# Adaptive-norm block with mLSTM heads and stick-breaking attention heads

A Trainium2 kernel in raw Bass, and a series of changes to it. Each change is traced through the code, then its result is given.

The kernel runs in stages, each with its own SBUF and PSUM buffers and semaphores. In `stage_project` sync loads weights into `wraw` and input chunks into `hraw`, and both are split into a high part (`whi`, `hhi`, made by scalar copies) and a low part (`wlo`, `hlo`, made by subtraction), so that three matmuls per `k` give a near-fp32 product in one of eight PSUM banks. Scalar and vector engines evacuate the banks and sync stores the results, ordered by `full`, `free`, `ready` and `st_a`; `h_hi` and `h_lo` count the chunk splits, `w_hi` and `w_lo` the weight splits. In `stage_attend` the scalar engine turns scores into `keep`, the vector engine scans them into `prod`, and the tensor engine transposes and weighs the results, with counters per step. The class `Count` works out the thresholds inside a `Fori` from the trip register.

## The inputs

The reference program's inputs, by name, type and shape:

~~~text
x: float32 [1, 4096, 1024]
c: float32 [1, 1024]
w_ada: float32 [1024, 3072]
b_ada: float32 [3072]
g_pre: float32 [1024]
w_in: float32 [1024, 4616]
b_igate: float32 [4]
b_fgate: float32 [4]
conv_w: float32 [4, 1024]
conv_b: float32 [1024]
g_ml_head: float32 [4, 128]
w_out: float32 [1024, 1024]
g_post: float32 [1024]
~~~

## The kernel

This version passes the check below. Parts that the changes do not touch are left out, as marked.

~~~python
import concourse.bass as bass
from concourse import mybir
from contextlib import ExitStack
F32 = mybir.dt.float32
F32R = mybir.dt.float32r
BF16 = mybir.dt.bfloat16
ALU = mybir.AluOpType
ACT = mybir.ActivationFunctionType
P = 128
D = 1024
S = 4096
KT = D // P
CH = 512
NCH = S // CH
TPC = CH // P
NT = S // P
MH, MD = 4, 128
SH, SD = 8, 64
EPS = 1e-6
K_SCALE = float(MD) ** -0.5
Z_SCALE = float(SD) ** -0.5
BIG = 1.0e30
C_QK, C_V, C_O, C_Z, C_G = 0, 1024, 1536, 2048, 2560
C_SQ, C_SK, C_SV, C_SZ = 2568, 3080, 3592, 4104
class Count:
    def __init__(self, start=0):
        self.now, self.reg, self.per = start, None, 0
    def enter(self, reg, per):
        self.first, self.reg, self.per = self.now, reg, per
    def leave(self, trips):
        assert self.now - self.first == self.per, (self.now - self.first, self.per)
        self.now, self.reg = self.first + self.per * trips, None
    def value(self, more=0):
        if self.reg is None or not self.per:
            return self.now + more
        return self.reg * self.per + (self.now + more)
    def up(self, k=1):
        self.now += k
        return self.value()
def identity(pool, tile, sem, n):
    pool.memset(tile, 0.0).then_inc(sem, 1)
    pool.wait_ge(sem, n + 1)
    pool.affine_select(out=tile, in_=tile, compare_op=ALU.not_equal, fill=1.0, base=0,
                       pattern=[[-1, P]], channel_multiplier=1).then_inc(sem, 1)
def stage_norm(nc, x, c, w_ada, b_ada, g_pre, g_post, hT_d, gg_d):
    NB = 3 * D // CH
    with ExitStack() as ctx:
        sb = lambda n, s, d=F32: ctx.enter_context(nc.sbuf_tensor("n_" + n, s, d))
        ps = lambda n, s, d=F32: ctx.enter_context(nc.psum_tensor("n_" + n, s, d))
        sem = lambda n: ctx.enter_context(nc.semaphore("n_" + n))
# ... lines 51 to 81 left out
            def pair(i, ahead):
                for p in range(2):
                    if ahead:
                        sp.wait_ge(xn_ready, 2 * TPC * i + TPC * (p + 1))
                        sp.dma_start(xt[:, p], x_v[2 * i + (2 + p)]).then_inc(x_in[p], 16)
                    sp.wait_ge(a_evac, KT * i + KT // 2 * (p + 2))
                    sp.wait_ge(v_evac, KT * i + KT // 2 * (p + 2))
                    sp.dma_start(hT_d[2 * i + p], hout[:]).then_inc(h_out, 16)
# ... lines 90 to 99 left out
        def _(pool):
            identity(pool, ident[:], id_ready, 0)
            pool.memset(one[:], 1.0).then_inc(id_ready, 1)
# ... lines 103 to 166 left out
        def _(pe):
# ... lines 168 to 180 left out
            with pe.Fori(0, NCH // 2) as i:
                for p in range(2):
                    pe.wait_ge(xn_ready, 2 * TPC * i + TPC * (p + 1))
                    for k in range(KT):
                        pe.wait_ge(a_evac if k % 2 == 0 else v_evac, KT * i + KT // 2 * p + k // 2 + 1)
# ... lines 186 to 188 left out
CONV, SPLIT, VO, ZV, GATED = range(5)
GROUPS = [
# ... lines 191 to 196 left out
def stage_project(nc, w_in, b_igate, b_fgate, conv_w, conv_b, g_ml, hT_d, out):
    NG = len(GROUPS)
    W = 1024
    with ExitStack() as ctx:
        sb = lambda n, s, d=F32: ctx.enter_context(nc.sbuf_tensor("p_" + n, s, d))
        ps = lambda n, s, d=F32: ctx.enter_context(nc.psum_tensor("p_" + n, s, d))
        sem = lambda n: ctx.enter_context(nc.semaphore("p_" + n))
# ... lines 204 to 226 left out
        def banks(kind):
            return 5 if kind == GATED else 8
        def uses(kind, s):
            return sum(b % 4 == s for b in range(banks(kind)))
        def by_ready(kind, b):
            return kind in (CONV, SPLIT) or (kind == ZV and b % 2 == 0)
        def ready_uses(kind, s):
            return sum(b % 4 == s and by_ready(kind, b) for b in range(banks(kind)))
        def low_uses(kind, s):
            return uses(kind, s) if kind == SPLIT else 0
        def enter(cs, i, pers):
            for c, per in zip(cs, pers):
                c.enter(i, per)
        def leave(cs):
            for c in cs:
                c.leave(NCH // 2)
        @block.sync
        def _(sp):
# ... lines 245 to 250 left out
            def load_w(cols):
                at = 0
                for c0, w in cols:
                    sp.dma_start(wraw[:, :, at:at + w], w_in[:, c0:c0 + w].rearrange("(k p) n -> p k n", p=P)).then_inc(w_ld, 16)
                    at += w
# ... lines 256 to 260 left out
            def place(kind, b, n, low=False):
                if kind == CONV:
                    return qk_v[b // 4][n, :, :, b % 4, :]
                if kind == SPLIT:
                    return ch_v[("sq", "sk")[b // 4] + ("l" if low else "h")][n, b % 4]
                if kind in (VO, ZV):
                    return nat_v[(("v", "so") if kind == VO else ("szg", "sbv"))[b % 2]][n, b // 2]
                return ch_v["sbz"][n, b] if b < 4 else g_v[n]
            sp.dma_start(hraw[:], h_v[0]).then_inc(h_in, 16)
            load_w(GROUPS[0][1])
            rdy, freed, stored, stored_low = ([Count() for _ in range(4)], [Count(1) for _ in range(8)],
                                              [Count(1) for _ in range(4)], [Count(1) for _ in range(4)])
            h_split = Count()
            for g, (kind, _) in enumerate(GROUPS):
                if g + 1 < NG:
                    sp.wait_ge(w_hi, KT * (g + 1))
                    sp.wait_ge(w_lo, KT * (g + 1))
                    load_w(GROUPS[g + 1][1])
                with sp.Fori(0, NCH // 2) as i:
# ... lines 280 to 284 left out
                    for p in range(2):
                        sp.wait_ge(h_lo, h_split.up())
                        sp.dma_start(hraw[:], h_v[2 * i + (p + 1)]).then_inc(h_in, 16)
                        for b in range(banks(kind)):
                            s = b % 4
# ... lines 290 to 295 left out
                            if by_ready(kind, b):
                                sp.wait_ge(ready[s], rdy[s].up())
                            else:
                                sp.wait_ge(free[b], freed[b].value())
                            sp.dma_start(place(kind, b, 2 * i + p), tile).then_inc(st_a[s], 16)
                            if kind == SPLIT:
                                stored_low[s].up()
                                sp.wait_ge(free[b], freed[b].value())
                                sp.dma_start(place(kind, b, 2 * i + p, True), ob[:, s]).then_inc(st_b[s], 16)
                    leave(rdy + freed + stored + stored_low + [h_split])
            for s in range(4):
                sp.wait_ge(st_a[s], 16 * stored[s].now)
                sp.wait_ge(st_b[s], 16 * stored_low[s].now)
        @block.tensor
        def _(pe):
            for b in range(8):
                pe.sem_inc(full[b], 1)
            got = Count()
            bank_free = [Count() for _ in range(8)]
            for g, (kind, _) in enumerate(GROUPS):
                pe.wait_ge(w_hi, KT * (g + 1))
                pe.wait_ge(w_lo, KT * (g + 1))
                with pe.Fori(0, NCH // 2) as i:
                    got.enter(i, 2)
                    enter(bank_free, i, [2 * (b < banks(kind)) for b in range(8)])
                    for p in range(2):
                        n = got.up()
                        pe.wait_ge(h_hi, n)
                        pe.wait_ge(h_lo, n)
                        for b in range(banks(kind)):
                            pe.wait_ge(free[b], bank_free[b].up())
                            for k in range(KT):
                                if kind in (VO, ZV):
                                    t, c = slice((b // 2) * P, (b // 2 + 1) * P), slice((b % 2) * CH, (b % 2 + 1) * CH)
                                    dst = bank[b][:]
                                    hl = [(hhi[:, p, k, t], whi[:, k, c]), (hhi[:, p, k, t], wlo[:, k, c]), (hlo[:, p, k, t], whi[:, k, c])]
                                else:
                                    m = 8 if b >= 4 and kind == GATED else P
                                    c = slice(b * P, b * P + m)
                                    dst = bank[b][0:m, :]
                                    hl = [(whi[:, k, c], hhi[:, p, k]), (whi[:, k, c], hlo[:, p, k]), (wlo[:, k, c], hhi[:, p, k])]
                                for q, (stationary, moving) in enumerate(hl):
                                    last = pe.matmul(dst, stationary, moving, start=(k == 0 and q == 0), stop=(k == KT - 1 and q == 2))
                            last.then_inc(full[b], 1)
                    leave(bank_free + [got])
        @block.gpsimd
        def _(pool):
            pool.memset(vh[:], 0.0).then_inc(zero_ready, 1)
            pool.wait_ge(zero_ready, 1)
            for q in range(2):
                pool.dma_start(out["sbv"][0:1, q * 256:(q + 1) * 256], vh[0:1, :]).then_inc(zero_out, 16)
            pool.wait_ge(zero_out, 32)
            pool.wait_ge(h_hi, 1)
            pool.tensor_tensor(hlo[:, 0], hraw[:], hhi[:, 0].bitcast(F32), ALU.subtract).then_inc(h_lo, 1)
            got, vin, vstep, vout = Count(1), Count(), Count(), Count()
            def hold(semaphore, value):
                pool.wait_ge(semaphore, value)
                pool.sem_inc(pool_held, 1)
            for g, (kind, _) in enumerate(GROUPS):
                dv = g in (2, 3)
                if g == 2:
                    for s in range(4):
                        pool.wait_ge(st_a[s], 16 * (2 * 2 * NCH + 1))
                with pool.Fori(0, NCH // 2) as i:
                    enter([got, vin, vstep, vout], i, [2, 256 * dv, 24 * dv, 256 * dv])
                    for p in range(2):
                        pool.wait_ge(h_hi, got.up())
                        pool.tensor_tensor(hlo[:, 1 - p], hraw[:], hhi[:, 1 - p].bitcast(F32), ALU.subtract).then_inc(h_lo, 1)
                        if not dv:
                            continue
                        for e in range(2):
                            row = 16 * P * (g - 2) + (4 * i + (2 * p + e)) * P
                            for q in range(2):
                                cols = slice(q * 256, (q + 1) * 256)
                                pool.dma_start(va[:], out["sbv"][bass.ds(row, P), cols]).then_inc(dv_in, 16)
                                pool.dma_start(vb[:], out["sbv"][bass.ds(row + 1, P), cols]).then_inc(dv_in, 16)
                                pool.wait_ge(dv_in, vin.up(32))
                                pool.tensor_tensor(va[:], va[:], vb[:], ALU.subtract).then_inc(dv_step, 1)
                                hold(dv_step, vstep.up())
                                pool.tensor_copy(vh[:].bitcast(F32R), va[:]).then_inc(dv_step, 1)
                                pool.wait_ge(dv_step, vstep.up())
                                pool.tensor_tensor(vb[:].bitcast(F32R), va[:], vh[:], ALU.subtract).then_inc(dv_step, 1)
                                hold(dv_step, vstep.up())
                                dst = out["dw"][4 * q:4 * q + 4, 4 * (g - 2) + i, :, 2 * p + e, :].rearrange("h p e -> p h e")
# ... lines 380 to 382 left out
                    leave([got, vin, vstep, vout])
            pool.wait_ge(dv_out, vout.now)
        @block.scalar
        def _(act):
            act.wait_ge(h_in, 16)
            act.copy(hhi[:, 0], hraw[:]).then_inc(h_hi, 1)
            for b in range(8):
                act.sem_inc(free[b], 1)
# ... lines 391 to 393 left out
            for g, (kind, cols) in enumerate(GROUPS):
                width = sum(w for _, w in cols)
                act.wait_ge(w_ld, wl.up(16 * len(cols)))
                if g:
                    last_bank = banks(GROUPS[g - 1][0]) - 1
                    act.wait_ge(full[last_bank], fulls[last_bank].value())
                for k in range(KT):
                    act.copy(whi[:, k, 0:width], wraw[:, k, 0:width]).then_inc(w_hi, 1)
                with act.Fori(0, NCH // 2) as i:
                    conv = kind == CONV
# ... lines 404 to 407 left out
                    for p in range(2):
                        n = got.up()
                        act.wait_ge(h_in, 16 * n)
                        last_bank = banks(kind) - 1
                        act.wait_ge(full[last_bank], fulls[last_bank].value())
                        act.copy(hhi[:, 1 - p], hraw[:]).then_inc(h_hi, 1)
                        def conv_gate(b):
                            act.wait_ge(conv_done, cdone.up())
                            act.activation(ob[:, b % 4], y[:, b % 2], ACT.Sigmoid).then_inc(sig_step, 1)
                        for b in range(banks(kind)):
                            s = b % 4
                            act.wait_ge(full[b], fulls[b].up())
                            if kind == CONV:
                                act.copy(u[:, b % 2, 3:], bank[b][:]).then_inc(u_ready, 1)
                                if b:
                                    conv_gate(b - 1)
                            elif kind == SPLIT:
                                other = (b + 4) % 8
                                act.wait_ge(free[other], freed[other].value())
                                act.wait_ge(st_a[s], 16 * slot[s].up())
                                act.copy(oa[:, s].bitcast(F32R), bank[b][:]).then_inc(ready[s], 1)
                            elif kind == VO and b % 2:
                                act.wait_ge(st_a[s], 16 * slot[s].up())
                                act.activation(oa[:, s], bank[b][:], ACT.Sigmoid).then_inc(free[b], 1)
                            elif (kind == ZV and b % 2 == 0) or (kind == GATED and b < 4):
                                act.wait_ge(st_a[s], 16 * slot[s].up())
                                act.activation(ob[:, s], bank[b][:], ACT.Sigmoid).then_inc(sig_step, 1)
                            else:
                                slot[s].up()
                            freed[b].up()
                        if kind == CONV:
                            conv_gate(7)
                            for b in range(8):
                                slot[b % 4].up()
                    leave([got, cdone] + fulls + slot + freed)
        @block.vector
        def _(dve):
            for s in range(4):
                dve.sem_inc(st_a[s], 16)
                dve.sem_inc(st_b[s], 16)
            dve.memset(tail[:], 0.0).then_inc(conv_step, 1)
            dve.wait_ge(conv_step, 1)
            dve.wait_ge(small_in, 80)
            fulls, slot, slot_b = [Count(1) for _ in range(8)], [Count() for _ in range(4)], [Count() for _ in range(4)]
            rdy, freed, ur, cs, sg = [Count() for _ in range(4)], [Count(1) for _ in range(8)], Count(), Count(1), Count()
            for g, (kind, cols) in enumerate(GROUPS):
                width = sum(w for _, w in cols)
                for k in range(KT):
                    dve.wait_ge(w_hi, KT * g + k + 1)
                    dve.tensor_tensor(wlo[:, k, 0:width], wraw[:, k, 0:width], whi[:, k, 0:width].bitcast(F32),
                                      ALU.subtract).then_inc(w_lo, 1)
                with dve.Fori(0, NCH // 2) as i:
                    conv = kind == CONV
                    gated = {CONV: 8, ZV: 4, GATED: 4}.get(kind, 0)
                    enter([ur, cs, sg], i, [16 * conv, 64 * conv, 2 * gated])
                    enter(freed, i, [2 * (b < banks(kind)) for b in range(8)])
                    enter(fulls, i, [2 * (b < banks(kind)) for b in range(8)])
                    enter(slot, i, [2 * uses(kind, s) for s in range(4)])
                    enter(slot_b, i, [2 * low_uses(kind, s) for s in range(4)])
                    enter(rdy, i, [2 * ready_uses(kind, s) for s in range(4)])
                    for p in range(2):
                        def conv_out(b):
                            s = b % 4
                            dve.wait_ge(sig_step, sg.up())
                            dve.wait_ge(st_a[s], 16 * slot[s].up())
                            dve.scalar_tensor_tensor(out=oa[:, s], in0=y[:, b % 2], scalar=1.0 if b < 4 else K_SCALE,
                                                     in1=ob[:, s], op0=ALU.mult, op1=ALU.mult).then_inc(ready[s], 1)
                        for b in range(banks(kind)):
                            s = b % 4
                            if kind == CONV:
                                fulls[b].up()
                                rdy[s].up()
                                uu, yy = u[:, b % 2], y[:, b % 2]
                                dve.wait_ge(u_ready, ur.up())
                                dve.wait_ge(free[b], freed[b].value())
                                dve.tensor_copy(uu[:, 0:3], tail[:, b]).then_inc(conv_step, 1)
                                dve.wait_ge(conv_step, cs.up())
                                dve.tensor_copy(tail[:, b], uu[:, CH:CH + 3]).then_inc(free[b], 1)
                                freed[b].up()
                                dve.tensor_scalar(yy, uu[:, 0:CH], cw[:, 0, b:b + 1], cb[:, b:b + 1], ALU.mult, ALU.add).then_inc(conv_step, 1)
                                for j in range(1, 4):
                                    dve.wait_ge(conv_step, cs.up())
                                    dve.scalar_tensor_tensor(out=yy, in0=uu[:, j:j + CH], scalar=cw[:, j, b:b + 1], in1=yy,
                                                             op0=ALU.mult, op1=ALU.add).then_inc(conv_step if j < 3 else conv_done, 1)
                                if b:
                                    conv_out(b - 1)
                                continue
                            dve.wait_ge(full[b], fulls[b].up())
                            freed[b].up()
                            if by_ready(kind, b):
                                rdy[s].up()
                            if kind == SPLIT:
                                slot[s].up()
                                dve.wait_ge(ready[s], rdy[s].value())
                                dve.wait_ge(st_b[s], 16 * slot_b[s].up())
                                dve.tensor_tensor(ob[:, s].bitcast(F32R), bank[b][:], oa[:, s], ALU.subtract).then_inc(free[b], 1)
                            elif (kind == ZV and b % 2 == 0) or (kind == GATED and b < 4):
                                dve.wait_ge(sig_step, sg.up())
                                dve.wait_ge(st_a[s], 16 * slot[s].up())
                                if kind == ZV:
                                    dve.wait_ge(ready[(s + 2) % 4], rdy[(s + 2) % 4].value())
                                    dve.tensor_tensor(y[:, 0], bank[b][:], ob[:, s], ALU.mult).then_inc(free[b], 1)
                                    dve.wait_ge(free[b], freed[b].value())
                                    dve.tensor_tensor(oa[:, s], y[:, 0], gml[:], ALU.mult).then_inc(ready[s], 1)
                                else:
                                    dve.tensor_tensor(oa[:, s], bank[b][:], ob[:, s], ALU.mult).then_inc(free[b], 1)
                            elif kind == GATED:
                                dve.wait_ge(st_a[s], 16 * slot[s].up())
                                dve.tensor_scalar(oa[0:8, s], bank[b][0:8, :], gbias[:], None, ALU.add).then_inc(free[b], 1)
                            elif kind == VO and b % 2:
                                slot[s].up()
                            else:
                                dve.wait_ge(st_a[s], 16 * slot[s].up())
                                dve.tensor_copy(oa[:, s], bank[b][:]).then_inc(free[b], 1)
                        if kind == CONV:
                            conv_out(7)
                    leave([ur, cs, sg] + fulls + freed + slot + slot_b + rdy)
def stage_gates(nc, d, cols):
    with ExitStack() as ctx:
        sb = lambda n, s, dt=F32: ctx.enter_context(nc.sbuf_tensor("g_" + n, s, dt))
        ps = lambda n, s, dt=F32: ctx.enter_context(nc.psum_tensor("g_" + n, s, dt))
        sem = lambda n: ctx.enter_context(nc.semaphore("g_" + n))
        ig, fg, soft, logf, b, u, m, carry, keep = (sb(n, [MH, S]) for n in
            ("ig", "fg", "soft", "logf", "b", "u", "m", "carry", "keep"))
        ends = sb("ends", [MH, 2, NT])
        mprev, mlast = cols["mprev"], sb("mlast", [P, MH, NT])
        xw, xs, xe = (sb(n, [P, NT, MH]) for n in ("xw", "xs", "xe"))
        mcol = sb("mcol", [P, NT, MH])
        ident = sb("ident", [P, P])
        tr = [ps(f"tr{k}", [P, NT, MH]) for k in range(3)]
        g_in, const, act_step, dve_step, tr_done, ends_out, ends_in = (sem(n) for n in
            ("g_in", "const", "act_step", "dve_step", "tr_done", "ends_out", "ends_in"))
# ... lines 540 to 553 left out
        def _(pool):
            identity(pool, ident[:], const, 0)
            pool.memset(keep[:], 1.0).then_inc(const, 1)
            pool.memset(carry[:], 0.0).then_inc(const, 1)
            pool.memset(ends[:], 0.0).then_inc(const, 1)
            pool.wait_ge(const, 5)
            pool.memset(keep[:, 0:S:P], 0.0).then_inc(const, 1)
        @block.scalar
        def _(act):
            act.wait_ge(g_in, 32)
            act.activation(soft[:], fg[:], ACT.Abs).then_inc(act_step, 1)
            act.wait_ge(act_step, 1)
            act.activation(soft[:], soft[:], ACT.Exp, scale=-1.0).then_inc(act_step, 1)
            act.wait_ge(act_step, 2)
            act.activation(soft[:], soft[:], ACT.Ln, bias=1.0).then_inc(act_step, 1)
            act.wait_ge(dve_step, 12)
            act.activation(cols["wk"][:], xw[:], ACT.Exp).then_inc(act_step, 1)
            act.activation(cols["decay"][:], xs[:], ACT.Exp).then_inc(act_step, 1)
            act.activation(cols["floor"][:], xe[:], ACT.Exp, scale=-1.0).then_inc(act_step, 1)
        @block.vector
        def _(dve):
            dve.wait_ge(act_step, 3)
            dve.scalar_tensor_tensor(out=logf[:], in0=fg[:], scalar=0.0, in1=soft[:],
                                     op0=ALU.min, op1=ALU.subtract).then_inc(dve_step, 1)
            dve.wait_ge(dve_step, 1)
            dve.wait_ge(const, 6)
            dve.tensor_tensor_scan(b[:], keep[:], logf[:], 0.0, ALU.mult, ALU.add).then_inc(dve_step, 1)
            dve.wait_ge(dve_step, 2)
            dve.tensor_tensor(u[:], ig[:], b[:], ALU.subtract).then_inc(dve_step, 1)
            dve.tensor_copy(carry[:, P:S:P], b[:, P - 1:S - P:P]).then_inc(dve_step, 1)
            dve.wait_ge(dve_step, 4)
# ... lines 585 to 592 left out
            dve.wait_ge(ends_in, 32)
            dve.tensor_tensor(xw[:], tr[0][:], mlast[:].rearrange("p h c -> p c h"), ALU.subtract).then_inc(dve_step, 1)
            dve.tensor_tensor(xs[:].rearrange("p c h -> p h c"), mprev[:], mlast[:], ALU.subtract).then_inc(dve_step, 1)
            dve.tensor_tensor(xe[:], tr[2][:], mcol[:], ALU.add).then_inc(dve_step, 1)
        @block.tensor
        def _(pe):
            pe.wait_ge(const, 2)
            pe.wait_ge(dve_step, 5)
            for q, rows in enumerate((u, m, b)):
                for c in range(NT):
                    last = pe.transpose(tr[q][:, c, :], rows[:, c * P:(c + 1) * P], ident[0:MH, 0:MH])
                last.then_inc(tr_done, 1)
def stage_attend(nc, d):
    STEPS = []
# ... lines 607 to 611 left out
    N = len(STEPS)
    row_last = {r: max(k for k, s in enumerate(STEPS) if s[1] == r) for r in range(NCH)}
    ZB, RB = 3, 3
    KB, PB = 4, 3
    LEAD = 6
    with ExitStack() as ctx:
        sb = lambda n, s, dt=F32: ctx.enter_context(nc.sbuf_tensor("a_" + n, s, dt))
        ps = lambda n, s, dt=F32: ctx.enter_context(nc.psum_tensor("a_" + n, s, dt))
        sem = lambda n: ctx.enter_context(nc.semaphore("a_" + n))
# ... lines 621 to 644 left out
        def by_pool(k):
            return k % 4 == 2
        def pool_lows(k):
            return (k + 1) // 4
        def dve_lows(k):
            return k - pool_lows(k)
        NP, ND = pool_lows(N), dve_lows(N)
        def lo_col(k):
            _, _, c, j, q = STEPS[k]
            return q * P if c == j else 0
        def width(k):
            _, _, c, j, q = STEPS[k]
            return (q + 1) * P if c == j else CH
        @block.sync
        def _(sp):
            def load_chunk(k, h):
                t, hh = slice(k * CH, (k + 1) * CH), (slice(h * SD, (h + 1) * SD) if isinstance(h, int) else bass.ds(h * SD, SD))
                for tile, part, src in ((q_sb, 0, "sqh"), (q_sb, 1, "sql"), (khi, 0, "skh"), (khi, 1, "skh"), (klo, 0, "skl"), (klo, 1, "skl")):
                    sp.dma_start(tile[part * SD:(part + 1) * SD, t].bitcast(F32), d[src][hh, t]).then_inc(chunk_in[k], 16)
                sp.dma_start(dw[:, k * TPC:(k + 1) * TPC, :].bitcast(F32), d["dw"][h, k]).then_inc(chunk_in[k], 16)
            def load_gate(r, h):
                c, hh = NCH - 1 - r, (slice(h * SD, (h + 1) * SD) if isinstance(h, int) else bass.ds(h * SD, SD))
                sp.dma_start(gate[:, r % 2], d["sbz"][hh, c * CH:(c + 1) * CH]).then_inc(gate_in[r % 2], 16)
# ... lines 668 to 673 left out
            def head(h, last):
                for r in range(NCH):
                    c = NCH - 1 - r
                    if not last:
                        sp.wait_ge(sum_done, NCH * h + (r + 1 + SUM0))
                        sp.sem_inc(held_sp, 1)
                        load_chunk(c, h + 1)
                    sp.wait_ge(gated, NCH * h + (r + 1))
                    sp.sem_inc(held_sp, 1)
                    hh = slice(h * SD, (h + 1) * SD) if isinstance(h, int) else bass.ds(h * SD, SD)
                    sp.dma_start(d["hsb"][c * TPC:(c + 1) * TPC, hh, :].rearrange("j e t -> e j t"),
                                 osum[:, r % 2].rearrange("e (j t) -> e j t", j=TPC)).then_inc(o_st[r % 2], 16)
                    if r + 2 < NCH:
                        load_gate(r + 2, h)
# ... lines 688 to 695 left out
        def _(pool):
# ... lines 697 to 704 left out
            with pool.Fori(0, SH) as h:
                def finish_row(r):
# ... lines 707 to 714 left out
                    pool.wait_ge(gate_in[r % 2], h * (16 * NCH // 2) + 16 * (r // 2 + 1))
                    pool.tensor_tensor(osum[:, r % 2], osum[:, r % 2], gate[:, r % 2], ALU.mult).then_inc(gated, 1)
                for k in range(N):
                    if by_pool(k):
                        t = lo_col(k)
                        pool.wait_ge(tile_done, NP * h + (pool_lows(k + 1) + TILE0))
                        pool.tensor_tensor(lo[:, k % 4, t:], tile[:, t:], hi[:, k % 4, t:].bitcast(F32), ALU.subtract).then_inc(pool_lo_done, 1)
                    for r in range(NCH):
                        if row_last[r] + 7 == k:
# ... lines 724 to 728 left out
        def _(pe):
# ... lines 730 to 737 left out
            with pe.Fori(0, SH) as h:
                def scores(k):
                    n, r, c, j, q = STEPS[k]
                    if q == 0:
                        pe.wait_ge(chunk_in[j], h * 112 + 112)
                    pe.wait_ge(keep_done, N * h + (k + 1))
                    w, bank = width(k), z[k % ZB]
                    t, s = c * CH + q * P, slice(j * CH, j * CH + w)
# ... lines 746 to 750 left out
                def turn(k):
# ... lines 752 to 759 left out
                    for i in range(q if c == j else 0, TPC):
                        last = pe.transpose(rt[k % RB][:, i * P:(i + 1) * P], prod[:, n % PB, i, q * P:(q + 1) * P], ident[:])
                    last.then_inc(rt_done, 1)
                def weigh(k):
                    n, r, c, j, q = STEPS[k]
# ... lines 765 to 779 left out
                    if k < N:
                        turn(k)
                    if k >= 3:
                        weigh(k - 3)
        @block.scalar
        def _(act):
            act.sem_inc(keep_done, KEEP0)
            act.sem_inc(tile_done, TILE0)
            act.wait_ge(ve_tr, 1)
            act.copy(v_e[:], z[0][0:SD, 0:SH * NT]).then_inc(ve_done, 1)
            with act.Fori(0, SH) as h:
                def gate_of(k):
                    w = width(k)
                    act.wait_ge(z_done, N * h + (k + 1))
                    act.wait_ge(scan_done, N * h + (k + 1))
                    act.activation(keep[:, k % KB, 0:w], z[k % ZB][:, 0:w], ACT.Sigmoid, scale=-Z_SCALE).then_inc(keep_done, 1)
                def row_out(r):
                    act.wait_ge(av_done, N * h + (row_last[r] + 1 + AV0))
                    act.wait_ge(sum_done, NCH * h + (r + 1))
                    act.copy(lowsum[:, r % 2], acc[r % 2][SD:P, :]).then_inc(low_done, 1)
                for k in range(LEAD):
                    gate_of(k)
                for k in range(N):
                    if k + LEAD < N:
                        gate_of(k + LEAD)
                    t = lo_col(k)
                    act.wait_ge(rt_done, N * h + (k + 1 + RT0))
                    act.wait_ge(av_done, N * h + (k + 1))
                    act.copy(hi[:, k % 4, t:], rt[k % RB][:, t:]).then_inc(hi_done, 1)
                    if by_pool(k):
                        act.copy(tile[:, t:], rt[k % RB][:, t:]).then_inc(tile_done, 1)
                    for r in range(NCH):
                        if row_last[r] + 4 == k:
                            row_out(r)
                row_out(NCH - 1)
        @block.vector
        def _(dve):
            dve.sem_inc(scan_done, SCAN0)
            dve.sem_inc(lo_done, LO0)
            dve.sem_inc(sum_done, SUM0)
            for p in range(2):
                dve.sem_inc(o_st[p], 16)
            dve.wait_ge(const, 6)
            with dve.Fori(0, SH) as h:
                def scan(k):
                    n, r, c, j, q = STEPS[k]
                    w = width(k)
                    dve.wait_ge(keep_done, N * h + (k + 1 + KEEP0))
                    dve.wait_ge(rt_done, N * h + (TPC * (n - PB + 1) + RT0))
                    first = 1.0
                    if c != j:
                        dve.wait_ge(scan_done, N * h + (k - 4 + 1 + SCAN0))
                        first = prod[:, (n - 1) % PB, q, 0:1]
                    dve.tensor_tensor_scan(prod[:, n % PB, q, 0:w][:, ::-1], keep[:, k % KB, 0:w][:, ::-1], zeros[:, 0:w],
                                           first, ALU.mult, ALU.add).then_inc(scan_done, 1)
                def row_out(r):
                    dve.wait_ge(low_done, NCH * h + (r + 1))
                    dve.wait_ge(o_st[r % 2], h * (16 * NCH // 2) + 16 * (r // 2 + 1))
                    dve.tensor_tensor(osum[:, r % 2], acc[r % 2][0:SD, :], lowsum[:, r % 2], ALU.add).then_inc(sum_done, 1)
                for k in range(LEAD):
                    scan(k)
                for k in range(N):
                    if k + LEAD < N:
                        scan(k + LEAD)
                    t = lo_col(k)
                    if not by_pool(k):
                        dve.wait_ge(hi_done, N * h + (k + 1))
                        dve.tensor_tensor(lo[:, k % 4, t:], rt[k % RB][:, t:], hi[:, k % 4, t:].bitcast(F32), ALU.subtract).then_inc(lo_done, 1)
                    for r in range(NCH):
                        if row_last[r] + 4 == k:
                            row_out(r)
                row_out(NCH - 1)
def stage_mix(nc, d, cols, x, w_out, gg_d, y):
    VW = MD + 1
    with ExitStack() as ctx:
        sb = lambda n, s, dt=F32: ctx.enter_context(nc.sbuf_tensor("m_" + n, s, dt))
        ps = lambda n, s, dt=F32: ctx.enter_context(nc.psum_tensor("mp_" + n, s, dt))
        sem = lambda n: ctx.enter_context(nc.semaphore("m_" + n))
# ... lines 858 to 887 left out
        def after(eng, semaphore, value):
            if not isinstance(value, int) or value > 0:
                eng.wait_ge(semaphore, value)
        def over_chunks(eng, body, ahead):
            body(0, 0, 0)
            body(1, 0, 1)
            pairs = (NT - 2 - ahead) // 2
            with eng.Fori(0, pairs) as i:
                for p in range(2):
                    body(2 * i + (2 + p), i + 1, p)
            for c in range(2 + 2 * pairs, NT):
                body(c, c // 2, c % 2)
        @block.sync
        def _(sp):
            def load(c, p):
                dst = [(qT, d["mlq"][c]), (kT, d["mlk"][c])]
                for tile, src in dst:
                    sp.dma_start(tile[:, p], src).then_inc(ch_in[p], 16)
                rows = slice(c * P, (c + 1) * P) if isinstance(c, int) else bass.ds(c * P, P)
                sp.dma_start(v[:, p, :, 0:MD], d["v"][rows, :].rearrange("t (h e) -> t h e", h=MH)).then_inc(ch_in[p], 16)
                sp.dma_start(so[:, p], d["so"][rows, :].rearrange("t (h e) -> t h e", h=MH)).then_inc(ch_in[p], 16)
                sp.dma_start(szg[:, p], d["szg"][rows, :].rearrange("t (h e) -> t h e", h=MH)).then_inc(ch_in[p], 16)
                sp.dma_start(mb[:, p], d["m"][:, rows].unsqueeze(0).to_broadcast([P, MH, P])).then_inc(ch_in[p], 16)
                sp.dma_start(sbt[:, p], d["hsb"][c].rearrange("(k p) t -> p k t", p=P)).then_inc(ch_in[p], 16)
            def load_x(c, p):
                rows = slice(c * P, (c + 1) * P) if isinstance(c, int) else bass.ds(c * P, P)
                sp.dma_start(xt[:, p], x[0, rows, :]).then_inc(x_in[p], 16)
# ... lines 915 to 918 left out
            def store(c, p):
                after(sp, e["fin_done"], c + 1)
                rows = slice(c * P, (c + 1) * P) if isinstance(c, int) else bass.ds(c * P, P)
                sp.sem_inc(e["held"], 1)
                sp.dma_start(y[0, rows, :], ot[:, p]).then_inc(out_st[p], 16)
# ... lines 924 to 940 left out
        def _(pool):
# ... lines 942 to 948 left out
            def body(c, half, p):
# ... lines 950 to 953 left out
                after(pool, e["shi_done"], c + 1)
                pool.tensor_tensor(slo[:, p], sbt[:, p], shi[:, p].bitcast(F32), ALU.subtract).then_inc(e["slo_done"], 1)
                if not (isinstance(c, int) and c == 0):
                    pool.wait_ge(x_in[1 - p], 16 * (half + p))
# ... lines 958 to 966 left out
            def turn_and_score(c, half, p):
                after(pe, ch_in[p], 112 * half + 112)
                after(pe, e["mlo_done"], c - 1)
                for h in range(MH):
                    last = pe.transpose(t_ps[:, h], kT[:, p, h], ident[:])
                last.then_inc(e["k_tr"], 1)
                after(pe, e["pm_done"], c)
                for h in range(MH):
                    last = pe.matmul(s_ps[:, h], kT[:, p, h], qT[:, p, h], start=True, stop=True)
                last.then_inc(e["s_done"], 1)
            def project(ks, parts, nb):
                for k in ks:
                    hi, lo = parts[0][:, k % MH], parts[1][:, k % MH]
                    cc = slice(nb * CH, (nb + 1) * CH)
                    for q, (a, b) in enumerate(((hi, whi), (hi, wlo), (lo, whi))):
                        last = pe.matmul(y_ps[nb][:], a, b[:, k, cc], start=(k == MH and q == 0), stop=(k == MH - 1 and q == 2))
                return last
            def project_sb(c, p):
                after(pe, e["slo_done"], c + 1)
                for nb in range(2):
                    after(pe, e["yc_done"], 2 * c - 1 + nb)
                    project(range(MH, KT), (shi[:, p], slo[:, p]), nb)
            def turn_h(c):
                after(pe, e["hf_done"], MH * (c + 1))
                after(pe, e["kn_done"], MH * (c + 2 if not (isinstance(c, int) and c == NT - 1) else c + 1))
                for h in range(MH):
                    last = pe.transpose(t_ps[:, h], hf[:, h], ident[:])
                last.then_inc(e["h_tr"], 1)
            def project_ml(c, p):
                after(pe, e["mlo_done"], c + 1)
                for nb in range(2):
                    project(range(MH), (mhi, mlo), nb).then_inc(e["y_done"], 1)
# ... lines 999 to 1012 left out
            def body(c, half, p):
                turn_and_score(c, half, p)
                first = isinstance(c, int) and c == 0
                if not first:
                    project_sb(c - 1, 1 - p)
                    turn_h(c - 1)
                recur(c, p)
                if not first:
                    project_ml(c - 1, 1 - p)
# ... lines 1022 to 1033 left out
            def split_w():
                act.wait_ge(e["w_in"], 16)
                for k in range(KT):
                    act.copy(whi[:, k], wraw[:, k]).then_inc(e["w_hi"], 1)
            def split_h(c):
                after(act, e["h_tr"], c + 1)
                after(act, e["y_done"], 2 * c)
                act.copy(mhi[:], t_ps[:]).then_inc(e["mhi_done"], 1)
# ... lines 1042 to 1100 left out
            def newton(step, base, r0, var, t1, t2, r, n):
                dve.tensor_tensor(t1[:, 0:n], r0[:, 0:n], r0[:, 0:n], ALU.mult).then_inc(step, 1)
                dve.wait_ge(step, base + 1)
                dve.tensor_tensor(t2[:, 0:n], t1[:, 0:n], var[:, 0:n], ALU.mult).then_inc(step, 1)
                dve.wait_ge(step, base + 2)
                dve.tensor_scalar(t1[:, 0:n], t2[:, 0:n], -0.5, 1.5, ALU.mult, ALU.add).then_inc(step, 1)
                dve.wait_ge(step, base + 3)
                dve.tensor_tensor(r[:, 0:n], r0[:, 0:n], t1[:, 0:n], ALU.mult).then_inc(step, 1)
                dve.wait_ge(step, base + 4)
            def low_h(c):
                after(dve, e["mhi_done"], c + 1)
                dve.tensor_tensor(mlo[:], t_ps[:], mhi[:].bitcast(F32), ALU.subtract).then_inc(e["mlo_done"], 1)
# ... lines 1113 to 1177 left out
def program(nc, x, c, w_ada, b_ada, g_pre, w_in, b_igate, b_fgate, conv_w, conv_b, g_ml_head, w_out, g_post, y):
    def scratch(name, *shape):
        return nc.dram_tensor("scratch_" + name, shape, F32, kind="Internal").ap()
# ... lines 1181 to 1190 left out
    with ExitStack() as ctx:
        cols = {k: ctx.enter_context(nc.sbuf_tensor("c_" + k, [P, NT, MH], F32)) for k in ("u", "wk", "decay", "floor")}
        cols["mprev"] = ctx.enter_context(nc.sbuf_tensor("c_mprev", [P, MH, NT], F32))
# ... lines 1194 to 1196 left out
def kernel(x, c, w_ada, b_ada, g_pre, w_in, b_igate, b_fgate, conv_w, conv_b, g_ml_head, w_out, g_post):
# ... lines 1198 to 1204 left out
    aps = [nc.dram_tensor(k, a.shape, F32, kind="ExternalInput").ap() for k, a in arrays.items()]
    y = nc.dram_tensor("out_y", (1, S, D), F32, kind="ExternalOutput").ap()
# ... lines 1207 to 1209 left out
~~~

## The check

Each version is built for the chip and then run in the instruction-level simulator with its race detector on. The run must end, and the outputs must be finite and agree with the reference within bounds. A version can fail by a data race (a PSUM bank conflict among them), a semaphore race, a deadlock, NaN or inf, wrong values, a read of memory that it has not written, or a refusal by the build. The simulator fills memory that was never written with NaN and refuses most reads of bytes that still belong to an earlier tile.

## Change 1, to the kernel above

~~~diff
--- before.py
+++ after.py
@@ -313,8 +313,6 @@
             got = Count()
             bank_free = [Count() for _ in range(8)]
             for g, (kind, _) in enumerate(GROUPS):
-                pe.wait_ge(w_hi, KT * (g + 1))
-                pe.wait_ge(w_lo, KT * (g + 1))
                 with pe.Fori(0, NCH // 2) as i:
                     got.enter(i, 2)
                     enter(bank_free, i, [2 * (b < banks(kind)) for b in range(8)])
@@ -325,6 +323,9 @@
                         for b in range(banks(kind)):
                             pe.wait_ge(free[b], bank_free[b].up())
                             for k in range(KT):
+                                if p == 0 and b == 0:
+                                    pe.wait_ge(w_hi, KT * g + k + 1)
+                                    pe.wait_ge(w_lo, KT * g + k + 1)
                                 if kind in (VO, ZV):
                                     t, c = slice((b // 2) * P, (b // 2 + 1) * P), slice((b % 2) * CH, (b % 2 + 1) * CH)
                                     dst = bank[b][:]
@@ -357,10 +358,11 @@
                     for s in range(4):
                         pool.wait_ge(st_a[s], 16 * (2 * 2 * NCH + 1))
                 with pool.Fori(0, NCH // 2) as i:
-                    enter([got, vin, vstep, vout], i, [2, 256 * dv, 24 * dv, 256 * dv])
+                    enter([got, vin, vstep, vout], i, [2 * (g == 0), 256 * dv, 24 * dv, 256 * dv])
                     for p in range(2):
-                        pool.wait_ge(h_hi, got.up())
-                        pool.tensor_tensor(hlo[:, 1 - p], hraw[:], hhi[:, 1 - p].bitcast(F32), ALU.subtract).then_inc(h_lo, 1)
+                        if g == 0:
+                            pool.wait_ge(h_hi, got.up())
+                            pool.tensor_tensor(hlo[:, 1 - p], hraw[:], hhi[:, 1 - p].bitcast(F32), ALU.subtract).then_inc(h_lo, 1)
                         if not dv:
                             continue
                         for e in range(2):
@@ -449,7 +451,7 @@
             dve.wait_ge(conv_step, 1)
             dve.wait_ge(small_in, 80)
             fulls, slot, slot_b = [Count(1) for _ in range(8)], [Count() for _ in range(4)], [Count() for _ in range(4)]
-            rdy, freed, ur, cs, sg = [Count() for _ in range(4)], [Count(1) for _ in range(8)], Count(), Count(1), Count()
+            got, rdy, freed, ur, cs, sg = Count(1 + NCH), [Count() for _ in range(4)], [Count(1) for _ in range(8)], Count(), Count(1), Count()
             for g, (kind, cols) in enumerate(GROUPS):
                 width = sum(w for _, w in cols)
                 for k in range(KT):
@@ -459,7 +461,7 @@
                 with dve.Fori(0, NCH // 2) as i:
                     conv = kind == CONV
                     gated = {CONV: 8, ZV: 4, GATED: 4}.get(kind, 0)
-                    enter([ur, cs, sg], i, [16 * conv, 64 * conv, 2 * gated])
+                    enter([got, ur, cs, sg], i, [2 * (not conv), 16 * conv, 64 * conv, 2 * gated])
                     enter(freed, i, [2 * (b < banks(kind)) for b in range(8)])
                     enter(fulls, i, [2 * (b < banks(kind)) for b in range(8)])
                     enter(slot, i, [2 * uses(kind, s) for s in range(4)])
@@ -472,6 +474,9 @@
                             dve.wait_ge(st_a[s], 16 * slot[s].up())
                             dve.scalar_tensor_tensor(out=oa[:, s], in0=y[:, b % 2], scalar=1.0 if b < 4 else K_SCALE,
                                                      in1=ob[:, s], op0=ALU.mult, op1=ALU.mult).then_inc(ready[s], 1)
+                        if not conv:
+                            dve.wait_ge(h_hi, got.up())
+                            dve.tensor_tensor(hlo[:, 1 - p], hraw[:], hhi[:, 1 - p].bitcast(F32), ALU.subtract).then_inc(h_lo, 1)
                         for b in range(banks(kind)):
                             s = b % 4
                             if kind == CONV:
@@ -521,7 +526,7 @@
                                 dve.tensor_copy(oa[:, s], bank[b][:]).then_inc(free[b], 1)
                         if kind == CONV:
                             conv_out(7)
-                    leave([ur, cs, sg] + fulls + freed + slot + slot_b + rdy)
+                    leave([got, ur, cs, sg] + fulls + freed + slot + slot_b + rdy)
 def stage_gates(nc, d, cols):
     with ExitStack() as ctx:
         sb = lambda n, s, dt=F32: ctx.enter_context(nc.sbuf_tensor("g_" + n, s, dt))
~~~

The tensor engine's group-level waits on `w_hi` and `w_lo` become per-`k` waits in the first bank, and the `hlo` subtraction moves from gpsimd to the vector engine for non-`CONV` groups. Two things are to be checked: whether each chunk's `hlo` half is written exactly once, at the `h_hi` count of its `hraw`, and whether every matmul reading `whi` or `wlo` follows the wait covering that slice.

gpsimd splits one chunk before its loop, then under `if g == 0:` waits for `h_hi` at 2 to 9. The group it keeps, whose entry in `GROUPS` is left out, is the one `CONV` group. The vector engine subtracts under `if not conv:` from `Count(1 + NCH)`, which is 9; with 2 per trip and `leave` over four trips its groups take 10 to 17, 18 to 25 and so on. Each count thus has one writer. The scalar copy behind that count first waited for `full[last_bank]` of the preceding chunk, the last reader of that half. Reload n + 1 waits for `h_lo` at n. The vector engine's wait needs earlier subtractions, the preceding chunk's matmuls, evacuations and stores, and at a group's start the scalar engine's weight copies; none of these waits for the subtraction it guards, so it closes no circle.

The scalar engine adds one to `w_hi` after each `whi` slice in `k` order, and the vector engine does so on `w_lo`. In bank 0 of the first chunk `KT * g + k + 1` precedes the three matmuls of `k`. Other banks follow in program order, after the waits for `k` = 7 have covered all eight slices. Later trips repeat counts already reached.

Verdict: it passes the check.

Result: the version passed the check.

## Change 2, to the kernel above

~~~diff
--- before.py
+++ after.py
@@ -313,8 +313,6 @@
             got = Count()
             bank_free = [Count() for _ in range(8)]
             for g, (kind, _) in enumerate(GROUPS):
-                pe.wait_ge(w_hi, KT * (g + 1))
-                pe.wait_ge(w_lo, KT * (g + 1))
                 with pe.Fori(0, NCH // 2) as i:
                     got.enter(i, 2)
                     enter(bank_free, i, [2 * (b < banks(kind)) for b in range(8)])
~~~

The tensor engine's two waits at the start of each group in `stage_project`, on `w_hi` and `w_lo`, are removed. Two things are to be checked: whether its remaining waits on `h_hi`, `h_lo` and `free` order a group's first matmuls after the scalar engine's copies into `whi`, and whether they order those matmuls after the vector engine's subtractions into `wlo`.

Before group 0 the scalar engine runs `act.copy(hhi[:, 0], hraw[:]).then_inc(h_hi, 1)` and then `act.sem_inc(free[b], 1)` for all eight banks. The copies into `whi` come later in its stream, behind a wait on `w_ld`, and they add to `w_hi` alone. The tensor engine's first chunk waits for `h_hi` at 1, `h_lo` at 1 and `free[0]` at 1. The first and third are met by instructions ahead of every `whi` copy, and `h_lo` reaches 1 through gpsimd's subtraction, which waits for `h_hi` and gpsimd's own zero stores, not for a `whi` copy. So the matmul with `k` = 0 and `q` = 0 in bank 0 may read `whi[:, 0]` while the scalar engine is still writing it, or before. That is a race on `whi` in the first group.

The slices of `wlo` are written by the vector engine after `w_hi`, and they add to `w_lo` alone. The same three waits do not reach those subtractions either, so `wlo` is exposed as well. It is met second: both forms of the `hl` list put `whi` with `hhi` at `q` = 0 and bring in `wlo` only after it.

Verdict: it fails with a data race.

Result: the version failed with a data race.

~~~text
RaceCondition: Single-core race (core 0)
READ(p_whi) without proper synchronization with prior op WRITE(p_whi) which is Activation instruction #75, but this READ is only synchronized with Activation instructions through #74.
Prior Instruction I-3894 : ACT TensorCopy wait:S[p_w_ld]>=16 out=[dt.float32r@p_whi_set:[[8192, 128], [1, 1024]]] in=[dt.float32@p_wraw_set:[[8192, 128], [1, 1024]]]  update:S[p_w_hi]++1
Current Instruction I-1169 :  PE Matmult wait:S[p_free0]>=R[PE_tmp_1164] out=[dt.float32@p_bank0_set:[[512, 128], [1, 512]]] in=[dt.float32r@p_hhi_set:[[8192, 128], [1, 512]], dt.float32r@p_whi_set:[[8192, 128], [1, 128]]] start_tensor_calc=True stop_tensor_calc=False tile_size=(128, 128) tile_position=(0, 0) 
~~~

## Change 3, on top of change 1

~~~diff
--- before.py
+++ after.py
@@ -313,6 +313,8 @@
             got = Count()
             bank_free = [Count() for _ in range(8)]
             for g, (kind, _) in enumerate(GROUPS):
+                pe.wait_ge(w_hi, KT * (g + 1))
+                pe.wait_ge(w_lo, KT * (g + 1))
                 with pe.Fori(0, NCH // 2) as i:
                     got.enter(i, 2)
                     enter(bank_free, i, [2 * (b < banks(kind)) for b in range(8)])
~~~

The tensor engine's group-level waits for `KT * (g + 1)` on `w_hi` and `w_lo` are put back ahead of the `Fori`, and the per-`k` waits inside it remain. Two things are to be checked: whether both semaphores can reach that count before the tensor engine issues any matmul of group `g`, and whether the per-`k` values hold on every trip of the loop.

The count `KT * (g + 1)` needs eight scalar copies into `whi` and eight vector subtractions into `wlo` for group `g`. The copies wait for `w_ld` and, where `g` is above 0, for `full[last_bank]` of the last chunk of the group before, whose matmuls all stand ahead of the restored wait in the tensor engine's stream. Sync loads those weights at the top of its preceding group, after that group's own splits; group 0 is loaded before the loop. The subtractions wait only for `w_hi`, and the vector engine reaches them after its bank work and, outside `CONV`, its `hlo` subtractions of the group before, whose `h_hi` the scalar engine gave before copying the new weights. Nothing here needs a matmul of group `g`, so the wait is met.

Inside the `Fori`, `KT * g + k + 1` with `k` from 0 to 7 ends at `KT * g + 8`, the count just waited for. It holds no trip register and the semaphores only rise, so all four trips pass at once. `got` keeps its place in `leave`, so the `h_hi` thresholds are those of the version it starts from.

Verdict: it passes the check.

Result: the version passed the check.
